# A change to a kernel

A Trainium2 kernel in raw Bass for eight cores. Each change is traced through the code before it is run; then its result is given, and at the end why.

## The inputs

From the reference program:

~~~python
D_MODEL = 1024
BATCH = 1
SEQ = 256
DEPTH = 1
PLE_DIM = 256
MOBA_HEADS = 8
MOBA_HEAD_DIM = 64
MOBA_BLOCK = 256
MOBA_TOPK = 3
MOBA_Q_CHUNK = 32
ROPE_THETA = 500000.0
PARTIAL_ROT = MOBA_HEAD_DIM // 4
MOBA_W = MOBA_HEADS * MOBA_HEAD_DIM
MLA_HEADS = 8
MLA_Q_LORA = 512
MLA_KV_LORA = 256
MLA_NOPE = 64
MLA_ROPE = 32
MLA_V = 64
MLA_QK = MLA_NOPE + MLA_ROPE
MLA_ROPE_THETA = 10000.0
ATTN_Q_BLOCK = 128
PEER_HEADS = 8
PEER_N_KEYS = 128
PEER_N_EXPERTS = PEER_N_KEYS * PEER_N_KEYS
PEER_KEY_DIM = 256
PEER_TOPK = 16
PEER_TOKEN_CHUNK = 128
N_BRANCH = 2
IN_SPLITS = [MOBA_W, 2 * MOBA_W, 3 * MOBA_W, 3 * MOBA_W + MLA_Q_LORA,
             3 * MOBA_W + MLA_Q_LORA + MLA_KV_LORA,
             3 * MOBA_W + MLA_Q_LORA + MLA_KV_LORA + MLA_ROPE,
             3 * MOBA_W + MLA_Q_LORA + MLA_KV_LORA + MLA_ROPE + D_MODEL]
IN_COLS = 3 * MOBA_W + MLA_Q_LORA + MLA_KV_LORA + MLA_ROPE + N_BRANCH * D_MODEL
DEEPNORM_ALPHA = (2.0 * DEPTH) ** 0.25
NEG_INF = -1e30
def setup_inputs(seed: int = 0) -> dict:
    key = jax.random.key(seed)
    ks = jax.random.split(key, 24)
    f32 = jnp.float32
    L, D = DEPTH, D_MODEL
    def nrm(k, shape, scale):
        return jax.random.normal(k, shape, f32) * scale
    return {
        "x": nrm(ks[0], (BATCH, SEQ, D), 1.0),
        "p": nrm(ks[1], (DEPTH, BATCH, SEQ, PLE_DIM), 1.0),
        "w_in": nrm(ks[2], (L, D, IN_COLS), D ** -0.5),
        "b_gates": nrm(ks[3], (L, N_BRANCH, D), 0.02),
        "mla_q_norm": 1.0 + nrm(ks[4], (L, MLA_Q_LORA), 0.02),
        "w_q_up": nrm(ks[5], (L, MLA_Q_LORA, MLA_HEADS * MLA_QK), MLA_Q_LORA ** -0.5),
        "mla_kv_norm": 1.0 + nrm(ks[6], (L, MLA_KV_LORA), 0.02),
        "w_kv_up": nrm(ks[7], (L, MLA_KV_LORA, MLA_HEADS * (MLA_NOPE + MLA_V)), MLA_KV_LORA ** -0.5),
        "w_branch_moba": nrm(ks[8], (L, MOBA_W, D), MOBA_W ** -0.5),
        "w_branch_mla": nrm(ks[9], (L, MLA_HEADS * MLA_V, D), (MLA_HEADS * MLA_V) ** -0.5),
        "w_out": nrm(ks[10], (L, D, D), D ** -0.5 * DEEPNORM_BETA),
        "ln1_g": 1.0 + nrm(ks[11], (L, D), 0.02),
        "ln1_b": nrm(ks[12], (L, D), 0.02),
        "peer_w_q": nrm(ks[13], (L, D, PEER_HEADS * PEER_KEY_DIM), D ** -0.5),
        "peer_sub_keys": nrm(ks[14], (L, PEER_HEADS, 2, PEER_N_KEYS, PEER_KEY_DIM // 2), (PEER_KEY_DIM // 2) ** -0.5),
        "peer_u": nrm(ks[15], (L, PEER_N_EXPERTS, D), D ** -0.5),
        "peer_v": nrm(ks[16], (L, PEER_N_EXPERTS, D), DEEPNORM_BETA),
        "w_ple_proj": nrm(ks[17], (L, PLE_DIM, D), PLE_DIM ** -0.5 * DEEPNORM_BETA),
        "w_ple_gate": nrm(ks[18], (L, D, D), D ** -0.5),
        "b_ple_gate": nrm(ks[19], (L, D), 0.02),
        "ln2_g": 1.0 + nrm(ks[20], (L, D), 0.02),
        "ln2_b": nrm(ks[21], (L, D), 0.02),
    }
def setup_inputs(seed=0):
    import zlib
    import numpy as np
    out = dict(_drawn_inputs(seed))
    spreads = {}
    factors = {'b_gates': 8.0,
     'mla_q_norm': 7.383,
     'mla_kv_norm': 5.68,
     'b_ple_gate': 30.446,
     'ln2_g': 8.792,
     'ln2_b': 8.126}
    for name, (base, spread) in spreads.items():
        noise = np.random.default_rng([zlib.crc32(name.encode()), seed]).standard_normal(out[name].shape)
        drawn = base * np.exp(spread * noise) if base else spread * noise
        out[name] = __import__('jax').numpy.asarray(drawn.astype(out[name].dtype))
    for name, factor in factors.items():
        out[name] = (out[name] * factor).astype(out[name].dtype)
    return out
~~~

## The kernel

This version passes the check below. Parts that the changes do not touch are left out, as marked.

~~~python
from contextlib import ExitStack
import numpy as np
import concourse.bass as bass
from concourse import mybir
CORES = 8
P = 128
D = 1024
T = 256
NT = T // P
KD = D // P
TC = T // CORES
Q = P // TC
DQ = D // Q
KQ = DQ // P
H = 8
DH = 64
ROT = DH // 4
QLORA, KVLORA, ROPE = 512, 256, 32
DQK = DH + ROPE
W = H * DH
Q0, K0, V0, CQ0, CKV0 = 0, W, 2 * W, 3 * W, 3 * W + QLORA
GATE0 = CKV0 + KVLORA + ROPE
CKR = KVLORA + ROPE
KL, KK, KW = QLORA // P, KVLORA // P, W // P
PH, NK, DKH, TK = 8, 128, 128, 16
HP = 2 * PH
HQ = HP // Q
PLE = 256
KP = PLE // P
EXPERTS = NK * NK
GATHERS = PH * TK // Q
SLOTS = 8
LATE = 2
PLE_EARLY = 3
WE = 4
ROUTE_BANKS = ((4, 5, 6), (0, 1, 3))
ALPHA = 2.0 ** 0.25
LN_EPS, RMS_EPS = 1e-5, 1e-6
NEG = -1e30
LOWEST = -3.0e38
F32 = mybir.dt.float32
U32 = mybir.dt.uint32
ALU = mybir.AluOpType
ACT = mybir.ActivationFunctionType
AX_X = mybir.AxisListType.X
C_ID, C_TOK, C_IOTA, C_POS, C_ROPE = 0, P, P + TC, P + TC + TK, P + TC + TK + 1
ROPE_W = 2 * ROT + 2 * ROPE
OWN = NT
C_QN = C_ROPE + (NT + 1) * ROPE_W
C_KVN = C_QN + KL
C_P = C_KVN + KK
C_COLS = C_P + KP * TC
R_GATE, R_LN1, R_PLE, R_LN2 = 0, 2, 4, 5
ROWS = 7
R_POS, R_SEL = ROWS * DQ, ROWS * DQ + T
ROW_CHUNKS = R_SEL // 512
KB = 1024
class Steps:
    def __init__(self, sem):
        self.sem = sem
        self.n = 0
    def done(self, ins):
        ins.then_inc(self.sem, 1)
        self.n += 1
    def wait(self, eng):
        eng.wait_ge(self.sem, self.n)
def memory(nc):
    m = {}
    base = -(-nc.sbuf_base // 32) * 32
    def put(name, shape, off, dt=F32):
        m[name] = nc.alloc_sbuf_tensor_at(name, shape, dt, offset=base + off)
        return off + -(-int(np.prod(shape[1:])) * 4 // 32) * 32
# ... lines 73 to 76 left out
    assert o <= b
    put("w_br", [P, 2, KW, D], a)
    put("pwq1", [P, KD, D], a)
    o = put("w_q", [P, KD, W], b)
    o = put("w_cq", [P, KD, QLORA], o)
    assert o <= c
    put("w_gate1", [P, KD, D], b)
    put("pwq0", [P, KD, D], b)
    o = put("w_q_up", [P, KL, H * DQK], c)
    o = put("w_kv_up", [P, KK, 2 * W], o)
    assert o <= d
    o = put("subk", [P, HP, NK], c)
    put("w_ple_proj", [P, KP, D], o)
    put("w_gate0", [P, KD, D], d)
    put("w_out", [P, KD, D], d)
    put("w_ple_gate", [P, KD, D], d)
    for s in range(SLOTS):
        half = SLOTS // 2
        put(f"uv{s}", [P, 2 * D], (b if s < half else a) + s % half * 2 * D * 4)
    o = put("consts", [P, C_COLS], d + 32 * KB)
    o = put("rows", [P, ROWS, DQ], o)
    o = put("mask", [P, T], o)
    o = put("x_own", [P, DQ], o)
    o = put("select", [P, Q, Q, TC], o)
    o = put("avg", [P, P], o)
# ... lines 102 to 155 left out
    assert t <= o
    o = put("y", [P, 2, P], o)
    o = put("yT", [P, 2, P], o)
    o = put("sig", [P, 2, DQ], o)
    o = put("mergedT", [P, KQ, P], o)
    o = put("z", [P, DQ], o)
    o = put("h", [P, DQ], o)
    o = put("hT", [P, KQ, P], o)
    assert base + o <= nc.sbuf_usable_end, (base + o, nc.sbuf_usable_end)
    return m
PIECES = {"xT": 4, "w_ckv": 4, "rows4": 1, "consts": 1, "w_k": 2, "w_q": 1, "w_v": 2, "w_cq": 1, "w_kv_up": 1, "w_q_up": 1,
          "w_gate0": 1, "w_gate1": 1, "w_br": 2, "w_out": 4, "subk": 1, "pwq0": 4, "pwq1": 4, "w_ple_gate": KD,
          "w_ple_proj": KP}
SIGNALS = (
    "rows_full rows_ready x_own_full x_own_ready ckv_full k_full q_full cq_full cq_mean_full v_full ckvT_full krT_full kT_full qT_full cqT_full qup_full knT_full "
    "vm_full gate_full qmT_full scores_full probsT_full y_full yT_full branch_full mergedT_full mix_full mean_full "
    "var_full hT_full hrep_full pq_full pqT_full sims_full proj_full rT_full logits_full mean2_full var2_full "
    "ckv_squared cq_squared k_copied q_copied cq_copied krT_ready kT_ready qz_ready v_ready knT_ready vm_ready "
    "qm_split sig_ready probs_ready probsT_ready yT_ready mergedT_ready hT_ready hrep_ready pq_ready pqT_ready "
    "ckv_root cq_root std_ready std2_ready centred centred2 gate_exp gelu_ready ple_sig rT_even rT_odd "
    "zeroed consts_made ckv_ready k_roped q_roped ckvT_ready cqT_ready qm_roped nmax_ready gate_biased y_ready merged_ready "
    "mean_part var_part h_ready experts_ready gate_in dot_ready diag_ready r_ready mean2_part var2_part out_ready "
    "late_experts_ready out_written values_done dve_step").split()
def rope(nc, dve, dv, src, dst, tmp, table, heads, rot, done):
    half = rot // 2
    cos = table[:, 0:rot].unsqueeze(1).to_broadcast([P, heads, rot])
    sin = table[:, rot:2 * rot].unsqueeze(1).to_broadcast([P, heads, rot])
    a, b = (tmp[:, i, 0:heads * rot].rearrange("p (h d) -> p h d", d=rot) for i in range(2))
    dv.done(nc.vector.tensor_tensor(a, src, cos, ALU.mult))
    dv.done(nc.vector.tensor_tensor(b[:, :, 0:half], src[:, :, half:rot], sin[:, :, 0:half], ALU.mult))
    dv.done(nc.vector.tensor_tensor(b[:, :, half:rot], src[:, :, 0:half], sin[:, :, half:rot], ALU.mult))
    dv.wait(dve)
    done.done(nc.vector.tensor_tensor(dst, a, b, ALU.add))
    done.wait(dve)
def program(nc, io):
    m = memory(nc)
    ident = m["consts"][:, C_ID:C_ID + P]
    tok = m["consts"][:, C_TOK:C_TOK + TC]
    iota16 = m["consts"][:, C_IOTA:C_IOTA + TK]
    pT = m["consts"][:, C_P:C_P + KP * TC].rearrange("p (k t) -> p k t", k=KP)
    rows, small = m["rows"], m["small"]
    ss, rs = small[:, 0:NT], small[:, NT:2 * NT]
    cq_ss, cq_rs = small[:, 4:5], small[:, 5:6]
    mx, nmx, den, rden = (small[:, 8 + 4 * i:12 + 4 * i] for i in range(4))
    sums, squares, root = (small[:, 32 + 2 * i:34 + 2 * i] for i in range(3))
    r_sum = small[:, 38:39]
    nbest, total, inverse = small[:, 64:66], small[:, 66:68], small[:, 68:70]
    warm, rms_eps, ln_eps = small[:, 70:72], small[:, 72:73], small[:, 73:74]
    with ExitStack() as ctx:
        ps = [ctx.enter_context(nc.psum_tensor(f"bank{b}", [P, 512], F32)) for b in range(8)]
        s = {n: ctx.enter_context(nc.semaphore(n)) for n in SIGNALS}
        loaded = {n: [ctx.enter_context(nc.semaphore(f"{n}_piece{i}_in")) for i in range(count)] for n, count in PIECES.items()}
        v_in = [ctx.enter_context(nc.semaphore(f"late_v{i}_in")) for i in range(LATE)]
        uv_in = [ctx.enter_context(nc.semaphore(f"uv_slot{i}_in")) for i in range(SLOTS)]
        block = ctx.enter_context(nc.Block())
        def tile(bank, c, a, b):
            return ps[bank][c * TC:(c + 1) * TC, a:b]
        def cut(x, c):
            return x[:, c * TC:(c + 1) * TC]
        def arrived(eng, name, k=0):
            steps = m[name].shape[1] // PIECES[name]
            if k % steps == 0:
                eng.wait_ge(loaded[name][k // steps], 16)
        @block.sync
        def _(sp):
            def load(name, pieces=None):
                steps = m[name].shape[1] // PIECES[name]
                for i in range(PIECES[name]) if pieces is None else pieces:
                    k = slice(i * steps, (i + 1) * steps)
                    sp.dma_start(m[name][:, k], io[name][:, k]).then_inc(loaded[name][i], 16)
            for i in range(PIECES["xT"]):
                load("xT", [i])
                load("w_ckv", [i])
            for name in ("rows4", "consts", "w_k", "w_q", "w_cq", "w_v", "w_kv_up", "w_q_up", "w_gate0"):
                load(name)
            sp.wait_ge(s["cq_full"], 1)
            load("w_gate1")
            sp.wait_ge(s["v_full"], 1)
            load("w_br")
            sp.wait_ge(s["gate_full"], 1)
            load("w_out")
            sp.wait_ge(s["gate_full"], 2)
            load("pwq0")
            sp.wait_ge(s["qup_full"], 1)
            sp.wait_ge(s["vm_full"], NT)
            load("subk")
            sp.wait_ge(s["branch_full"], 2)
            load("pwq1")
            sp.wait_ge(s["mix_full"], 1)
            load("w_ple_gate", range(PLE_EARLY))
            sp.wait_ge(s["out_ready"], 1)
            sp.dma_start(io["out"], m["y_out"][:]).then_inc(s["out_written"], 16)
            sp.wait_ge(s["out_written"], 16)
        @block.gpsimd
        def _(pool):
            def gather(dst, table, index, arrived):
                pool.indirect_dma_start(out=dst, out_offset=None, in_=table, in_offset=bass.IndirectOffsetOnAxis(ap=index, axis=0)
                                        ).then_inc(arrived, 16)
            for g in range(GATHERS - LATE):
                if g % TK == 0:
                    pool.wait_ge(s["experts_ready"], g // TK + 1)
                if g >= SLOTS:
                    pool.wait_ge(s["values_done"], g - SLOTS + 1)
                else:
                    pool.wait_ge(s["pq_full"], g // (SLOTS // 2) + 1)
                gather(m[f"uv{g % SLOTS}"][:], io["uv"], m["expert"][:, g:g + 1], uv_in[g % SLOTS])
            halves = io["uv"].rearrange("e (w d) -> (e w) d", w=2)
            pool.wait_ge(s["late_experts_ready"], 1)
            for w in range(2):
                for i in range(LATE):
                    g = GATHERS - LATE + i
                    pool.wait_ge(s["values_done"], g - SLOTS + 1)
                    gather(m[f"uv{g % SLOTS}"][:, w * D:(w + 1) * D], halves, m["half_row"][:, w, i:i + 1],
                           (uv_in[g % SLOTS], v_in[i])[w])
            for k in range(PLE_EARLY, KD):
                pool.dma_start(m["w_ple_gate"][:, k], io["w_ple_gate"][:, k]).then_inc(loaded["w_ple_gate"][k], 16)
            for k in range(KP):
                pool.dma_start(m["w_ple_proj"][:, k], io["w_ple_proj"][:, k]).then_inc(loaded["w_ple_proj"][k], 16)
        @block.tensor
        def _(pe):
            def all_tokens(name, bank, full):
                cols = m[name].shape[2]
                for k in range(KD):
                    arrived(pe, name, k)
                    for n in range(NT):
                        last = nc.tensor.matmul(ps[bank + n][:, 0:cols], m["xT"][:, k, n * P:(n + 1) * P],
                                                m[name][:, k, :], start=(k == 0), stop=(k == KD - 1))
                last.then_inc(full, 1)
            def quartered(bank, at, cols, stationary, name, first=True, part=None):
                w = m[name] if part is None else m[name][:, part]
                if part is not None:
                    arrived(pe, name, part)
                for k in range(w.shape[1]):
                    if part is None:
                        arrived(pe, name, k)
                    for c in range(Q):
                        last = nc.tensor.matmul(tile(bank, c, at, at + cols), stationary(k), w[:, k, c * cols:(c + 1) * cols],
                                                start=(first and k == 0), stop=(k == w.shape[1] - 1))
                return last
            def turn(bank, at, x, width=P):
                return nc.tensor.transpose(ps[bank][0:width, at:at + P], x, ident)
# ... lines 297 to 306 left out
            for i in range(ROW_CHUNKS):
                nc.tensor.matmul(ps[4 + i][:, :], m["rows4"][:, R_SEL:R_SEL + P], m["rows4"][:, i * 512:(i + 1) * 512],
                                 start=True, stop=True).then_inc(s["rows_full"], 1)
            all_tokens("w_k", 2, s["k_full"])
            arrived(pe, "consts")
# ... lines 312 to 323 left out
            last.then_inc(s["krT_full"], 1)
            quartered(6, 0, P, own, "w_q").then_inc(s["q_full"], 1)
            pe.wait_ge(s["x_own_ready"], 1)
            quartered(7, 0, P, own, "w_cq").then_inc(s["cq_full"], 1)
            for n in range(NT):
                pe.wait_ge(s["k_roped"], n + 1)
# ... lines 330 to 338 left out
            pe.wait_ge(s["cq_squared"], 1)
            nc.tensor.matmul(ps[3][:, 0:1], m["avg"][:], cq_ss, start=True, stop=True).then_inc(s["cq_mean_full"], 1)
            arrived(pe, "w_kv_up")
            pe.wait_ge(s["ckvT_ready"], 1)
# ... lines 343 to 381 left out
            for b in range(2):
# ... lines 383 to 386 left out
                last.then_inc(s["probsT_full"], 1)
            quartered(3, 0, DQ, own, "w_gate1").then_inc(s["gate_full"], 1)
            for b, values in enumerate(("v", "vm")):
                pe.wait_ge(s["probsT_ready"], b + 1)
# ... lines 391 to 400 left out
            for b in range(2):
                pe.wait_ge(s["yT_ready"], b + 1)
                quartered(4 + b, 0, DQ, lambda k: cut(m["yT"][:, b, :], k), "w_br", part=b).then_inc(s["branch_full"], 1)
            pe.wait_ge(s["merged_ready"], 1)
            for i in range(KQ):
                last = turn(6, i * P, m["z"][:, i * P:(i + 1) * P])
            last.then_inc(s["mergedT_full"], 1)
            pe.wait_ge(s["mergedT_ready"], 1)
            quartered(7, 0, DQ, of("mergedT"), "w_out").then_inc(s["mix_full"], 1)
            pe.wait_ge(s["mean_part"], 1)
            nc.tensor.matmul(ps[0][:, 0:1], m["avg"][:], sums[:, 0:1], start=True, stop=True).then_inc(s["mean_full"], 1)
            pe.wait_ge(s["var_part"], 1)
            nc.tensor.matmul(ps[0][:, 2:3], m["avg"][:], squares[:, 0:1], start=True, stop=True).then_inc(s["var_full"], 1)
            pe.wait_ge(s["h_ready"], 1)
            for i in range(KQ):
                last = turn(1, i * P, m["h"][:, i * P:(i + 1) * P])
            last.then_inc(s["hT_full"], 1)
            def repeat(c):
                nc.tensor.matmul(ps[(2, 7)[c // 2]][:, c % 2 * DQ:(c % 2 + 1) * DQ], m["select"][:, c].rearrange("p j t -> p (j t)"),
                                 m["h"][:], start=True, stop=True).then_inc(s["hrep_full"], 1)
            repeat(0)
            pe.wait_ge(s["hT_ready"], 1)
            for e, (pq, turned, sims) in enumerate(ROUTE_BANKS):
                quartered(pq, 0, 2 * DKH, of("hT"), f"pwq{e}").then_inc(s["pq_full"], 1)
                pe.wait_ge(s["pq_ready"], e + 1)
                for i in range(2):
# ... lines 427 to 442 left out
            for g in range(GATHERS):
                pe.wait_ge(s["diag_ready"], g + 1)
                if g >= GATHERS - LATE:
                    pe.wait_ge(v_in[g - GATHERS + LATE], 16)
                for c in range(Q):
                    last = nc.tensor.matmul(tile(7, c, 0, DQ), m["w_diag"][:, g % WE, :],
                                            m[f"uv{g % SLOTS}"][:, D + c * DQ:D + (c + 1) * DQ],
                                            start=(g == 0), stop=(g == GATHERS - 1))
                last.then_inc(s["values_done"], 1)
            pe.wait_ge(s["r_ready"], 1)
            for i in range(KQ):
                turn((1, 5)[i], 0, m["r"][:, i * P:(i + 1) * P]).then_inc(s["rT_full"], 1)
            pe.wait_ge(s["rT_even"], 1)
            pe.wait_ge(s["rT_odd"], 1)
            quartered(4, 0, DQ, of("rT"), "w_ple_gate", first=False).then_inc(s["logits_full"], 1)
            quartered(2, 0, DQ, lambda k: pT[:, k, :], "w_ple_proj").then_inc(s["proj_full"], 1)
            nc.tensor.matmul(ps[0][:, 0:1], m["avg"][:], r_sum, start=True, stop=False)
            pe.wait_ge(s["mean2_part"], 1)
            nc.tensor.matmul(ps[0][:, 0:1], m["avg"][:], sums[:, 1:2], start=False, stop=True).then_inc(s["mean2_full"], 1)
            pe.wait_ge(s["var2_part"], 1)
            nc.tensor.matmul(ps[0][:, 2:3], m["avg"][:], squares[:, 1:2], start=True, stop=True).then_inc(s["var2_full"], 1)
        @block.scalar
        def _(act):
            def copy(dst, src):
                return nc.scalar.activation(dst, src, ACT.Copy)
            def spread(i, z, centred, var_part, var_full, std_ready):
                nc.scalar.activation(warm[:, 0:1], ident[:, 0:1], ACT.Sqrt)
                act.wait_ge(centred, 1)
                nc.scalar.activation(m["squared"][:], z, ACT.Square, accum_out=squares[:, i:i + 1]).then_inc(var_part, 1)
                act.wait_ge(var_full, 1)
                nc.scalar.activation(root[:, i:i + 1], ps[0][:, 2:3], ACT.Sqrt, bias=ln_eps).then_inc(std_ready, 1)
            act.wait_ge(s["ckv_full"], 1)
            for n in range(NT):
                nc.scalar.activation(m["sig"][:, n, :], ps[n][:, 0:KVLORA], ACT.Square,
                                     accum_out=ss[:, n:n + 1]).then_inc(s["ckv_squared"], 1)
            act.wait_ge(s["zeroed"], 1)
            act.wait_ge(s["ckv_squared"], NT)
            nc.scalar.activation(rs, ss, ACT.Sqrt, bias=rms_eps, scale=1.0 / KVLORA).then_inc(s["ckv_root"], 1)
            for i in range(ROW_CHUNKS):
                act.wait_ge(s["rows_full"], i + 1)
# ... lines 483 to 493 left out
            act.wait_ge(s["cq_full"], 1)
            nc.scalar.activation(m["z"][:, 0:P], ps[7][:, 0:P], ACT.Square, accum_out=cq_ss).then_inc(s["cq_squared"], 1)
            copy(m["cq"][:], ps[7][:, 0:P]).then_inc(s["cq_copied"], 1)
            for n in range(NT):
# ... lines 498 to 508 left out
            act.wait_ge(s["cq_mean_full"], 1)
            nc.scalar.activation(cq_rs, ps[3][:, 0:1], ACT.Sqrt, bias=rms_eps, scale=float(D) / QLORA).then_inc(s["cq_root"], 1)
            for i in range(2):
                act.wait_ge(s["knT_full"], i + 1)
# ... lines 513 to 521 left out
            for i in range(4):
                act.wait_ge(s["nmax_ready"], i + 1)
                nc.scalar.activation(m["probs"][:, i, :], m["probs"][:, i, :], ACT.Exp, bias=nmx[:, i:i + 1],
                                     accum_out=den[:, i:i + 1]).then_inc(s["probs_ready"], 1)
            for b in range(2):
                act.wait_ge(s["probsT_full"], b + 1)
# ... lines 528 to 548 left out
            for e in range(2):
                last = nc.scalar.activation(m["ex"][:, e, :], m["best"][:, e, :], ACT.Exp, bias=nbest[:, e:e + 1],
                                            accum_out=total[:, e:e + 1])
            last.then_inc(s["gate_exp"], 1)
            for g in range(GATHERS):
                act.wait_ge(s["dot_ready"], g + 1)
                nc.scalar.activation(m["act_gelu"][:, g:g + 1], m["act"][:, g:g + 1], ACT.Gelu).then_inc(s["gelu_ready"], 1)
            nc.scalar.activation(warm[:, 1:2], ident[:, 0:1], ACT.Sigmoid)
            act.wait_ge(s["rT_full"], 1)
            copy(m["rT"][:, 0, :], ps[1][:, 0:P]).then_inc(s["rT_even"], 1)
            act.wait_ge(s["logits_full"], 1)
            nc.scalar.activation(m["ple"][:], ps[4][:, 0:DQ], ACT.Sigmoid).then_inc(s["ple_sig"], 1)
            spread(1, m["z2"][:], s["centred2"], s["var2_part"], s["var2_full"], s["std2_ready"])
        @block.vector
        def _(dve):
            dv = Steps(s["dve_step"])
            ckv_ready, k_roped, q_roped, qm_roped = (Steps(x) for x in (s["ckv_ready"], s["k_roped"], s["q_roped"], s["qm_roped"]))
            def table(which, rot):
                o = C_ROPE + which * ROPE_W + (0 if rot == ROT else 2 * ROT)
                return m["consts"][:, o:o + 2 * rot]
            def scale_and_shift(i, z, gain, std_ready, out, done):
                dv.done(nc.vector.tensor_tensor(out, z, rows[:, gain, :], ALU.mult))
                dve.wait_ge(std_ready, 1)
                dv.done(nc.vector.reciprocal(root[:, i:i + 1], root[:, i:i + 1]))
                dv.wait(dve)
                nc.vector.scalar_tensor_tensor(out=out, in0=out, scalar=root[:, i:i + 1], in1=rows[:, gain + 1, :],
                                               op0=ALU.mult, op1=ALU.add).then_inc(done, 1)
            nc.vector.memset(rms_eps, RMS_EPS)
            nc.vector.memset(ln_eps, LN_EPS)
# ... lines 578 to 582 left out
            nc.vector.tensor_scalar(m["avg"][:].rearrange("p (j t) -> p j t", j=Q), tok.unsqueeze(1).to_broadcast([P, Q, TC]),
                                    1.0 / D, None, ALU.mult)
            dve.wait_ge(s["rows_ready"], ROW_CHUNKS)
            nc.vector.tensor_scalar(m["mask"][:], ps[3 + ROW_CHUNKS][:, R_POS % 512:R_POS % 512 + T],
                                    m["consts"][:, C_POS:C_POS + 1], NEG, ALU.is_gt, ALU.mult).then_inc(s["consts_made"], 1)
            dve.wait_ge(s["ckv_root"], 1)
            dv.done(nc.vector.reciprocal(rs, rs))
            dv.wait(dve)
            for n in range(NT):
                dv.done(nc.vector.tensor_scalar(m["ckv"][:, n, 0:KVLORA], ps[n][:, 0:KVLORA], rs[:, n:n + 1], None, ALU.mult))
# ... lines 593 to 599 left out
            nc.vector.tensor_tensor(m["ckvT"][:], ps[0][:, :].rearrange("p (k t) -> p k t", t=T),
                                    m["consts"][:, C_KVN:C_KVN + KK].unsqueeze(2).to_broadcast([P, KK, T]),
                                    ALU.mult).then_inc(s["ckvT_ready"], 1)
            dve.wait_ge(s["q_copied"], 1)
            x = m["q"][:].rearrange("p (h d) -> p h d", d=DH)[:, :, 0:ROT]
            rope(nc, dve, dv, x, x, m["rope_tmp"], table(OWN, ROT), 2, ROT, q_roped)
            dve.wait_ge(s["cq_root"], 1)
            dv.done(nc.vector.reciprocal(cq_rs, cq_rs))
            dve.wait_ge(s["cqT_full"], 1)
            nc.vector.tensor_tensor(m["cqT"][:].rearrange("p (c t) -> p c t", c=Q),
                                    ps[7][:, P:2 * P].rearrange("p (c t) -> p c t", c=Q),
                                    m["consts"][:, C_QN:C_QN + KL].unsqueeze(2).to_broadcast([P, KL, TC]),
                                    ALU.mult).then_inc(s["cqT_ready"], 1)
            dv.wait(dve)
            dve.wait_ge(s["qup_full"], 1)
            qm_roped.done(nc.vector.tensor_scalar(m["qm"][:], ps[7][:, 2 * P:2 * P + 2 * DQK], cq_rs, None, ALU.mult))
            qm_roped.wait(dve)
            x = m["qm"][:, P:2 * DQK].rearrange("p (e d) -> p e d", e=2)
            rope(nc, dve, dv, x, x, m["rope_tmp"], table(OWN, ROPE), 2, ROPE, qm_roped)
            for i in range(4):
                b, e = divmod(i, 2)
                dve.wait_ge(s["scores_full"], b + 1)
                dv.done(nc.vector.tensor_tensor_reduce(
                    out=m["probs"][:, i, :], in0=ps[4 + b][:, e * T:(e + 1) * T], in1=m["mask"][:],
                    scale=(DH ** -0.5, DQK ** -0.5)[b], scalar=LOWEST, op0=ALU.add, op1=ALU.max, accum_out=mx[:, i:i + 1]))
                dv.wait(dve)
                nc.vector.tensor_scalar(nmx[:, i:i + 1], mx[:, i:i + 1], -1.0, None, ALU.mult).then_inc(s["nmax_ready"], 1)
            dve.wait_ge(s["gate_full"], 1)
            nc.vector.tensor_tensor(m["sig"][:, 0, :], ps[2][:, 0:DQ], rows[:, R_GATE, :], ALU.add).then_inc(s["gate_biased"], 1)
            dve.wait_ge(s["probs_ready"], 4)
            dv.done(nc.vector.reciprocal(rden, den))
            dv.wait(dve)
            for b in range(2):
                dve.wait_ge(s["y_full"], b + 1)
                for e in range(2):
                    i = 2 * b + e
                    nc.vector.tensor_scalar(m["y"][:, b, e * DH:(e + 1) * DH], ps[b][:, e * DH:(e + 1) * DH],
                                            rden[:, i:i + 1], None, ALU.mult).then_inc(s["y_ready"], 1)
            dve.wait_ge(s["gate_full"], 2)
            nc.vector.tensor_tensor(m["sig"][:, 1, :], ps[3][:, 0:DQ], rows[:, R_GATE + 1, :], ALU.add).then_inc(s["gate_biased"], 1)
# ... lines 640 to 652 left out
            def top16(pairs):
                for src, _, vals, _ in pairs:
                    dv.done(nc.vector.max(vals[:, 0:8], src))
                dv.wait(dve)
                for src, rest, vals, idx in pairs:
                    dv.done(nc.vector.match_replace(rest, vals[:, 0:8], src, LOWEST))
                    dv.done(nc.vector.max_index(idx[:, 0:8], vals[:, 0:8], src))
                dv.wait(dve)
                for _, rest, vals, _ in pairs:
                    dv.done(nc.vector.max(vals[:, 8:16], rest))
                dv.wait(dve)
                for _, rest, vals, idx in pairs:
                    dv.done(nc.vector.max_index(idx[:, 8:16], vals[:, 8:16], rest))
                dv.wait(dve)
            for e in range(2):
                dve.wait_ge(s["sims_full"], e + 1)
# ... lines 669 to 673 left out
                dv.done(nc.vector.tensor_tensor(m["cand"][:, e, :].rearrange("p (a b) -> p a b", a=TK),
                                                m["topv"][:, 2 * e, :].unsqueeze(2).to_broadcast(grid),
                                                m["topv"][:, 2 * e + 1, :].unsqueeze(1).to_broadcast(grid), ALU.add))
                dv.wait(dve)
                top16([(m["cand"][:, e, :], m["cand2"][:, e, :], m["best"][:, e, :], m["bpos"][:, e, :])])
                dv.done(nc.vector.tensor_scalar(m["bab"][:, e, 0, :], m["bpos"][:, e, :], 4, None, ALU.logical_shift_right))
                dv.done(nc.vector.tensor_scalar(m["bab"][:, e, 1, :], m["bpos"][:, e, :], TK - 1, None, ALU.bitwise_and))
                dv.wait(dve)
                dv.done(nc.vector.tensor_copy(m["babf"][:, e], m["bab"][:, e]))
                dv.wait(dve)
                eq = m["eq"][:, e]
                dv.done(nc.vector.tensor_tensor(
                    eq, m["babf"][:, e].rearrange("p s k -> p (s k)").unsqueeze(2).to_broadcast([P, 2 * TK, TK]),
                    iota16.unsqueeze(1).to_broadcast([P, 2 * TK, TK]), ALU.is_equal))
                dv.wait(dve)
                eq4 = eq.rearrange("p (s k) a -> p s k a", s=2)
                dv.done(nc.vector.tensor_tensor(eq4, eq4, m["topf"][:, two, :].unsqueeze(2).to_broadcast([P, 2, TK, TK]),
                                                ALU.mult))
                dv.wait(dve)
                dv.done(nc.vector.tensor_reduce(m["key"][:, e].rearrange("p s k -> p (s k)"), eq, AX_X, ALU.add))
                dv.wait(dve)
                nc.vector.scalar_tensor_tensor(out=m["expert"][:, e * TK:(e + 1) * TK], in0=m["key"][:, e, 0, :],
                                               scalar=float(NK), in1=m["key"][:, e, 1, :], op0=ALU.mult,
                                               op1=ALU.add).then_inc(s["experts_ready"], 1)
            last = slice(TK - LATE, TK)
            dv.done(nc.vector.scalar_tensor_tensor(out=m["expert_last"][:], in0=m["key"][:, 1, 0, last], scalar=float(NK),
                                                   in1=m["key"][:, 1, 1, last], op0=ALU.mult, op1=ALU.add))
            dv.wait(dve)
            dv.done(nc.vector.tensor_scalar(m["half_row"][:, 0, :], m["expert_last"][:], 2.0, None, ALU.mult))
            nc.vector.tensor_scalar(m["half_row"][:, 1, :], m["expert_last"][:], 2.0, 1.0, ALU.mult,
                                    ALU.add).then_inc(s["late_experts_ready"], 1)
            nc.vector.tensor_scalar(nbest, m["best"][:, :, 0], -1.0, None, ALU.mult).then_inc(s["gate_in"], 1)
            dve.wait_ge(s["gate_exp"], 1)
            dv.done(nc.vector.reciprocal(inverse, total))
            dv.wait(dve)
            for e in range(2):
                dv.done(nc.vector.tensor_scalar(m["gates"][:, e * TK:(e + 1) * TK], m["ex"][:, e, :], inverse[:, e:e + 1],
                                                None, ALU.mult))
            dv.wait(dve)
            def diagonal(g):
                dve.wait_ge(s["gelu_ready"], g + 1)
                if g >= WE:
                    dve.wait_ge(s["values_done"], g - WE + 1)
                nc.vector.tensor_scalar(m["w_diag"][:, g % WE, :], tok, m["act_gelu"][:, g:g + 1], m["gates"][:, g:g + 1],
                                        ALU.mult, ALU.mult).then_inc(s["diag_ready"], 1)
            dve.wait_ge(s["hrep_ready"], 2)
            for g in range(GATHERS):
                dve.wait_ge(uv_in[g % SLOTS], 16 * (g // SLOTS + 1))
                u = m[f"uv{g % SLOTS}"][:, 0:D]
                nc.vector.scalar_tensor_tensor(out=u, in0=u, scalar=1.0, in1=m["h_rep"][:], op0=ALU.mult, op1=ALU.mult,
                                               accum_out=m["act"][:, g:g + 1]).then_inc(s["dot_ready"], 1)
                if g:
                    diagonal(g - 1)
            diagonal(GATHERS - 1)
            dve.wait_ge(s["values_done"], GATHERS)
            nc.vector.scalar_tensor_tensor(out=m["r"][:], in0=m["h"][:], scalar=ALPHA, in1=ps[7][:, 0:DQ],
                                           op0=ALU.mult, op1=ALU.add, accum_out=r_sum).then_inc(s["r_ready"], 1)
            dve.wait_ge(s["rT_full"], 2)
            nc.vector.tensor_copy(m["rT"][:, 1, :], ps[5][:, 0:P]).then_inc(s["rT_odd"], 1)
            dve.wait_ge(s["proj_full"], 1)
            dve.wait_ge(s["ple_sig"], 1)
            nc.vector.scalar_tensor_tensor(out=m["z2"][:], in0=m["ple"][:], scalar=1.0, in1=ps[2][:, 0:DQ], op0=ALU.mult,
                                           op1=ALU.mult, accum_out=sums[:, 1:2]).then_inc(s["mean2_part"], 1)
            dve.wait_ge(s["mean2_full"], 1)
            nc.vector.scalar_tensor_tensor(out=m["z2"][:], in0=m["z2"][:], scalar=ps[0][:, 0:1], in1=m["r"][:],
                                           op0=ALU.subtract, op1=ALU.add).then_inc(s["centred2"], 1)
            dve.wait_ge(s["centred2"], 1)
            scale_and_shift(1, m["z2"][:], R_LN2, s["std2_ready"], m["y_out"][:], s["out_ready"])
def token_order(core):
    return np.roll(np.arange(T), -core * TC)
def constants(core):
    c = np.zeros((P, C_P), np.float32)
    c[:, C_ID:C_ID + P] = np.eye(P, dtype=np.float32)
    order = token_order(core)
    own = np.tile(order[:TC], Q)
    c[:, C_POS] = own
    c[:, C_TOK:C_TOK + TC] = np.tile(np.eye(TC, dtype=np.float32), (Q, 1))
    c[:, C_IOTA:C_IOTA + TK] = np.arange(TK)
    for n, pos in enumerate([order[:P], order[P:], own]):
        o = C_ROPE + n * ROPE_W
        for rot, theta in ((ROT, 500000.0), (ROPE, 10000.0)):
            inv = np.power(np.float32(theta), -np.arange(0, rot, 2, dtype=np.float32) / np.float32(rot))
            ang = pos.astype(np.float32)[:, None] * inv[None, :].astype(np.float32)
            cos, sin = np.cos(ang), np.sin(ang)
            c[:, o:o + 2 * rot] = np.concatenate([cos, cos, -sin, sin], axis=1)
            o += 2 * rot
    return c
def kernel(**inputs):
    import concourse.bacc as bacc
    from concourse.bass_utils import run_bass_kernel_spmd
    i = {k: np.asarray(v) for k, v in inputs.items()}
    def tall(w):
        return w.reshape(-1, P, w.shape[1]).transpose(1, 0, 2)
    x, w_in = i["x"][0], i["w_in"][0]
    q_up = i["w_q_up"][0].reshape(QLORA, Q, 2, DQK)
    q_up = np.concatenate([q_up[..., :DH].reshape(QLORA, Q, 2 * DH), q_up[..., DH:].reshape(QLORA, Q, 2 * ROPE)], axis=2)
    kv_up = i["w_kv_up"][0].reshape(KVLORA, H, 2, DH).transpose(0, 2, 1, 3)
    pwq = tall(i["peer_w_q"][0]).reshape(P, KD, Q, 2, 2 * DKH)
    row = [i["b_gates"][0][0], i["b_gates"][0][1]] + [i[n][0] for n in ("ln1_g", "ln1_b", "b_ple_gate", "ln2_g", "ln2_b")]
    shared = {
        "w_ckv": tall(w_in[:, CKV0:CKV0 + CKR]),
        "w_k": tall(w_in[:, K0:K0 + W]),
        "w_q": tall(w_in[:, Q0:Q0 + W]),
        "w_cq": tall(w_in[:, CQ0:CQ0 + QLORA]),
        "w_v": tall(w_in[:, V0:V0 + W]),
        "w_gate0": tall(w_in[:, GATE0:GATE0 + D]),
        "w_gate1": tall(w_in[:, GATE0 + D:GATE0 + 2 * D]),
        "w_q_up": tall(q_up.reshape(QLORA, H * DQK)),
        "w_kv_up": tall(kv_up.reshape(KVLORA, 2 * W)),
        "w_br": np.stack([tall(i["w_branch_moba"][0]), tall(i["w_branch_mla"][0])], axis=1),
        "w_out": tall(i["w_out"][0]),
        "pwq0": pwq[:, :, :, 0].reshape(P, KD, D),
        "pwq1": pwq[:, :, :, 1].reshape(P, KD, D),
        "subk": i["peer_sub_keys"][0].reshape(HP, NK, DKH).transpose(2, 0, 1),
        "w_ple_proj": tall(i["w_ple_proj"][0]),
        "w_ple_gate": tall(i["w_ple_gate"][0]),
        "uv": np.concatenate([i["peer_u"][0], i["peer_v"][0]], axis=1),
    }
    rows = np.stack(row).reshape(ROWS, Q, DQ).transpose(1, 0, 2).reshape(Q, ROWS * DQ)
    groups = np.repeat(np.eye(Q, dtype=np.float32), TC, axis=1)
    norms = [i["mla_q_norm"][0].reshape(KL, P).T, i["mla_kv_norm"][0].reshape(KK, P).T]
    shared = {n: np.ascontiguousarray(a) for n, a in shared.items()}
    feeds = []
    for core in range(CORES):
        t = slice(core * TC, (core + 1) * TC)
        const = constants(core)
        const[:, C_QN:C_P] = np.concatenate(norms, axis=1)
        own = {"xT": tall(x[token_order(core)].T),
               "consts": np.concatenate([const, tall(i["p"][0, 0][t].T).reshape(P, KP * TC)], axis=1),
               "rows4": np.concatenate([rows, np.tile(token_order(core).astype(np.float32), (Q, 1)), groups], axis=1)}
# ... lines 804 to 806 left out
    for name, a in feeds[0].items():
        io[name[:-len("_dram")]] = nc.dram_tensor(name, a.shape, mybir.dt.from_np(a.dtype), kind="ExternalInput").ap()
    io["out"] = nc.dram_tensor("out_dram", (P, DQ), F32, kind="ExternalOutput").ap()
# ... lines 810 to 814 left out
~~~

## The check

Each version is built for the chip and then run in the instruction-level simulator with its race detector on. The run must end, and the outputs must be finite and agree with the reference within bounds. A version can fail by a data race, a semaphore race, a deadlock, NaN or inf, wrong values, a read of memory that it has not written, or a refusal by the build. The simulator fills memory that was never written with NaN and refuses most reads of bytes that still belong to an earlier tile. The race detector takes semaphore waits and drains, with what follows from them, as order. Queue order serves between TensorE's matmuls and transposes, except in the row-tile case below; on another engine it does not order a compute instruction's write after an earlier compute instruction's read, whatever the distance. It also counts as data races, when nothing orders them, two engines on one PSUM bank and 32-partition quadrant, reads included; two matmuls from different row tiles of one tiling mode into one bank and quadrant; and two Pool instructions in which different Q7 cores both read or both write the same 16 partitions, the cores being counted from each operand's start partition. A wait on an engine's compute instruction covers its earlier compute instructions. Most reads of SBUF or PSUM bytes last written under another tensor's name are refused, padding included.

## Change 1, to the kernel above

~~~diff
--- before.py
+++ after.py
@@ -33,6 +33,8 @@
 LATE = 2
 PLE_EARLY = 3
 WE = 4
+HALVES = 2
+HC = DQ // HALVES
 ROUTE_BANKS = ((4, 5, 6), (0, 1, 3))
 ALPHA = 2.0 ** 0.25
 LN_EPS, RMS_EPS = 1e-5, 1e-6
@@ -86,7 +88,7 @@
     o = put("w_kv_up", [P, KK, 2 * W], o)
     assert o <= d
     o = put("subk", [P, HP, NK], c)
-    put("w_ple_proj", [P, KP, D], o)
+    put("w_ple_proj", [P, HALVES * KP, Q * HC], o)
     put("w_gate0", [P, KD, D], d)
     put("w_out", [P, KD, D], d)
     put("w_ple_gate", [P, KD, D], d)
@@ -165,14 +167,14 @@
     return m
 PIECES = {"xT": 4, "w_ckv": 4, "rows4": 1, "consts": 1, "w_k": 2, "w_q": 1, "w_v": 2, "w_cq": 1, "w_kv_up": 1, "w_q_up": 1,
           "w_gate0": 1, "w_gate1": 1, "w_br": 2, "w_out": 4, "subk": 1, "pwq0": 4, "pwq1": 4, "w_ple_gate": KD,
-          "w_ple_proj": KP}
+          "w_ple_proj": HALVES * KP}
 SIGNALS = (
     "rows_full rows_ready x_own_full x_own_ready ckv_full k_full q_full cq_full cq_mean_full v_full ckvT_full krT_full kT_full qT_full cqT_full qup_full knT_full "
     "vm_full gate_full qmT_full scores_full probsT_full y_full yT_full branch_full mergedT_full mix_full mean_full "
     "var_full hT_full hrep_full pq_full pqT_full sims_full proj_full rT_full logits_full mean2_full var2_full "
     "ckv_squared cq_squared k_copied q_copied cq_copied krT_ready kT_ready qz_ready v_ready knT_ready vm_ready "
     "qm_split sig_ready probs_ready probsT_ready yT_ready mergedT_ready hT_ready hrep_ready pq_ready pqT_ready "
-    "ckv_root cq_root std_ready std2_ready centred centred2 gate_exp gelu_ready ple_sig rT_even rT_odd "
+    "ckv_root cq_root std_ready std2_ready centred bias2_ready gate_exp gelu_ready ple_sig rT_even rT_odd "
     "zeroed consts_made ckv_ready k_roped q_roped ckvT_ready cqT_ready qm_roped nmax_ready gate_biased y_ready merged_ready "
     "mean_part var_part h_ready experts_ready gate_in dot_ready diag_ready r_ready mean2_part var2_part out_ready "
     "late_experts_ready out_written values_done dve_step").split()
@@ -198,7 +200,7 @@
     cq_ss, cq_rs = small[:, 4:5], small[:, 5:6]
     mx, nmx, den, rden = (small[:, 8 + 4 * i:12 + 4 * i] for i in range(4))
     sums, squares, root = (small[:, 32 + 2 * i:34 + 2 * i] for i in range(3))
-    r_sum = small[:, 38:39]
+    sums2, squares2, mean_neg, var_bias = small[:, 74:76], small[:, 76:78], small[:, 78:79], small[:, 79:80]
     nbest, total, inverse = small[:, 64:66], small[:, 66:68], small[:, 68:70]
     warm, rms_eps, ln_eps = small[:, 70:72], small[:, 72:73], small[:, 73:74]
     with ExitStack() as ctx:
@@ -269,7 +271,7 @@
                            (uv_in[g % SLOTS], v_in[i])[w])
             for k in range(PLE_EARLY, KD):
                 pool.dma_start(m["w_ple_gate"][:, k], io["w_ple_gate"][:, k]).then_inc(loaded["w_ple_gate"][k], 16)
-            for k in range(KP):
+            for k in range(HALVES * KP):
                 pool.dma_start(m["w_ple_proj"][:, k], io["w_ple_proj"][:, k]).then_inc(loaded["w_ple_proj"][k], 16)
         @block.tensor
         def _(pe):
@@ -455,12 +457,22 @@
             pe.wait_ge(s["rT_even"], 1)
             pe.wait_ge(s["rT_odd"], 1)
             quartered(4, 0, DQ, of("rT"), "w_ple_gate", first=False).then_inc(s["logits_full"], 1)
-            quartered(2, 0, DQ, lambda k: pT[:, k, :], "w_ple_proj").then_inc(s["proj_full"], 1)
-            nc.tensor.matmul(ps[0][:, 0:1], m["avg"][:], r_sum, start=True, stop=False)
-            pe.wait_ge(s["mean2_part"], 1)
-            nc.tensor.matmul(ps[0][:, 0:1], m["avg"][:], sums[:, 1:2], start=False, stop=True).then_inc(s["mean2_full"], 1)
-            pe.wait_ge(s["var2_part"], 1)
-            nc.tensor.matmul(ps[0][:, 2:3], m["avg"][:], squares[:, 1:2], start=True, stop=True).then_inc(s["var2_full"], 1)
+            for i in range(HALVES):
+                for k in range(KP):
+                    arrived(pe, "w_ple_proj", i * KP + k)
+                    for c in range(Q):
+                        last = nc.tensor.matmul(tile(2, c, i * HC, (i + 1) * HC), pT[:, k, :],
+                                                m["w_ple_proj"][:, i * KP + k, c * HC:(c + 1) * HC],
+                                                start=(k == 0), stop=(k == KP - 1))
+                last.then_inc(s["proj_full"], 1)
+            for i in range(HALVES):
+                pe.wait_ge(s["mean2_part"], i + 1)
+                last = nc.tensor.matmul(ps[0][:, 0:1], m["avg"][:], sums2[:, i:i + 1], start=(i == 0), stop=(i == HALVES - 1))
+            last.then_inc(s["mean2_full"], 1)
+            for i in range(HALVES):
+                pe.wait_ge(s["var2_part"], i + 1)
+                last = nc.tensor.matmul(ps[3][:, 0:1], m["avg"][:], squares2[:, i:i + 1], start=(i == 0), stop=(i == HALVES - 1))
+            last.then_inc(s["var2_full"], 1)
         @block.scalar
         def _(act):
             def copy(dst, src):
@@ -558,7 +570,15 @@
             copy(m["rT"][:, 0, :], ps[1][:, 0:P]).then_inc(s["rT_even"], 1)
             act.wait_ge(s["logits_full"], 1)
             nc.scalar.activation(m["ple"][:], ps[4][:, 0:DQ], ACT.Sigmoid).then_inc(s["ple_sig"], 1)
-            spread(1, m["z2"][:], s["centred2"], s["var2_part"], s["var2_full"], s["std2_ready"])
+            nc.scalar.activation(warm[:, 0:1], ident[:, 0:1], ACT.Sqrt)
+            for i in range(HALVES):
+                half = slice(i * HC, (i + 1) * HC)
+                act.wait_ge(s["mean2_part"], i + 1)
+                nc.scalar.activation(m["squared"][:, half], m["z2"][:, half], ACT.Square,
+                                     accum_out=squares2[:, i:i + 1]).then_inc(s["var2_part"], 1)
+            act.wait_ge(s["bias2_ready"], 1)
+            act.wait_ge(s["var2_full"], 1)
+            nc.scalar.activation(root[:, 1:2], ps[3][:, 0:1], ACT.Sqrt, bias=var_bias).then_inc(s["std2_ready"], 1)
         @block.vector
         def _(dve):
             dv = Steps(s["dve_step"])
@@ -727,18 +747,31 @@
             diagonal(GATHERS - 1)
             dve.wait_ge(s["values_done"], GATHERS)
             nc.vector.scalar_tensor_tensor(out=m["r"][:], in0=m["h"][:], scalar=ALPHA, in1=ps[7][:, 0:DQ],
-                                           op0=ALU.mult, op1=ALU.add, accum_out=r_sum).then_inc(s["r_ready"], 1)
+                                           op0=ALU.mult, op1=ALU.add).then_inc(s["r_ready"], 1)
             dve.wait_ge(s["rT_full"], 2)
             nc.vector.tensor_copy(m["rT"][:, 1, :], ps[5][:, 0:P]).then_inc(s["rT_odd"], 1)
-            dve.wait_ge(s["proj_full"], 1)
             dve.wait_ge(s["ple_sig"], 1)
-            nc.vector.scalar_tensor_tensor(out=m["z2"][:], in0=m["ple"][:], scalar=1.0, in1=ps[2][:, 0:DQ], op0=ALU.mult,
-                                           op1=ALU.mult, accum_out=sums[:, 1:2]).then_inc(s["mean2_part"], 1)
+            dve.wait_ge(s["r_ready"], 1)
+            for i in range(HALVES):
+                half = slice(i * HC, (i + 1) * HC)
+                dve.wait_ge(s["proj_full"], i + 1)
+                dv.done(nc.vector.tensor_tensor(m["z2"][:, half], m["ple"][:, half], ps[2][:, half], ALU.mult))
+                dv.wait(dve)
+                nc.vector.scalar_tensor_tensor(out=m["z2"][:, half], in0=m["z2"][:, half], scalar=1.0, in1=m["r"][:, half],
+                                               op0=ALU.mult, op1=ALU.add, accum_out=sums2[:, i:i + 1]).then_inc(s["mean2_part"], 1)
             dve.wait_ge(s["mean2_full"], 1)
-            nc.vector.scalar_tensor_tensor(out=m["z2"][:], in0=m["z2"][:], scalar=ps[0][:, 0:1], in1=m["r"][:],
-                                           op0=ALU.subtract, op1=ALU.add).then_inc(s["centred2"], 1)
-            dve.wait_ge(s["centred2"], 1)
-            scale_and_shift(1, m["z2"][:], R_LN2, s["std2_ready"], m["y_out"][:], s["out_ready"])
+            dv.done(nc.vector.tensor_scalar(mean_neg, ps[0][:, 0:1], -1.0, None, ALU.mult))
+            dv.wait(dve)
+            nc.vector.scalar_tensor_tensor(out=var_bias, in0=ps[0][:, 0:1], scalar=mean_neg, in1=ln_eps, op0=ALU.mult,
+                                           op1=ALU.add).then_inc(s["bias2_ready"], 1)
+            dve.wait_ge(s["mean2_part"], HALVES)
+            dv.done(nc.vector.scalar_tensor_tensor(out=m["y_out"][:], in0=m["z2"][:], scalar=ps[0][:, 0:1], in1=rows[:, R_LN2, :],
+                                                   op0=ALU.subtract, op1=ALU.mult))
+            dve.wait_ge(s["std2_ready"], 1)
+            dv.done(nc.vector.reciprocal(root[:, 1:2], root[:, 1:2]))
+            dv.wait(dve)
+            nc.vector.scalar_tensor_tensor(out=m["y_out"][:], in0=m["y_out"][:], scalar=root[:, 1:2], in1=rows[:, R_LN2 + 1, :],
+                                           op0=ALU.mult, op1=ALU.add).then_inc(s["out_ready"], 1)
 def token_order(core):
     return np.roll(np.arange(T), -core * TC)
 def constants(core):
@@ -769,6 +802,7 @@
     q_up = np.concatenate([q_up[..., :DH].reshape(QLORA, Q, 2 * DH), q_up[..., DH:].reshape(QLORA, Q, 2 * ROPE)], axis=2)
     kv_up = i["w_kv_up"][0].reshape(KVLORA, H, 2, DH).transpose(0, 2, 1, 3)
     pwq = tall(i["peer_w_q"][0]).reshape(P, KD, Q, 2, 2 * DKH)
+    ple_proj = tall(i["w_ple_proj"][0]).reshape(P, KP, Q, HALVES, HC).transpose(0, 3, 1, 2, 4)
     row = [i["b_gates"][0][0], i["b_gates"][0][1]] + [i[n][0] for n in ("ln1_g", "ln1_b", "b_ple_gate", "ln2_g", "ln2_b")]
     shared = {
         "w_ckv": tall(w_in[:, CKV0:CKV0 + CKR]),
@@ -785,7 +819,7 @@
         "pwq0": pwq[:, :, :, 0].reshape(P, KD, D),
         "pwq1": pwq[:, :, :, 1].reshape(P, KD, D),
         "subk": i["peer_sub_keys"][0].reshape(HP, NK, DKH).transpose(2, 0, 1),
-        "w_ple_proj": tall(i["w_ple_proj"][0]),
+        "w_ple_proj": ple_proj.reshape(P, HALVES * KP, Q * HC),
         "w_ple_gate": tall(i["w_ple_gate"][0]),
         "uv": np.concatenate([i["peer_u"][0], i["peer_v"][0]], axis=1),
     }
~~~

### Trace

1. The diff, in order.
   - Constants: `HALVES = 2`, `HC = DQ // HALVES` = 256 // 2 = 128.
   - Memory: `w_ple_proj` becomes [P, 4, 512].
   - `PIECES["w_ple_proj"]` goes from 2 to 4, and in `SIGNALS` `centred2` is replaced by `bias2_ready`.
   - Small slots: `r_sum` (38) is gone. `sums2` 74:76, `squares2` 76:78, `mean_neg` 78 and `var_bias` 79 are new.
   - Pool: four projection DMAs instead of two.
   - TensorE: the projection goes into bank 2 in two column groups with one `proj_full` increment each. The mean goes to bank 0 column 0 from two `sums2` columns. The mean square goes to bank 3 column 0.
   - ScalarE: `spread(1, ...)` is replaced by two half `Square` instructions and a biased `Sqrt`.
   - VectorE: a half loop builds z2 = ple*proj + r, followed by mean, bias, normalise and output.
   - Host: `w_ple_proj` is reordered to (half, k, quarter, HC).

2. Space and semaphores. `w_ple_proj` was KP*D = 2*1024 floats and is now 4*512 = 2048 floats, so it takes the same bytes. `small` is allocated in left-out lines, so whether it is 80 columns wide cannot be shown here. Semaphores: `SIGNALS` keeps its count of 98, the pieces sum to 47, and `v_in` and `uv_in` add 2 + 8, giving 155. That is under the 256 on the core, of which some are reserved.

3. Does the host layout match the reads? `tall(...)` gives [P, KP, D], reshaped to (P, KP, Q, HALVES, HC) and transposed (0,3,1,2,4) to (P, half, k, c, col). Flattened, row i*KP+k holds c*HC+col. The matmul reads `[:, i * KP + k, c * HC:(c + 1) * HC]`, which is columns c*256 + i*128 + col of the original. It writes `tile(2, c, i * HC, (i + 1) * HC)`, partitions 32c..32c+31 and columns i*128... This agrees with the quartered layout of `ple` and `r`.

4. Arrival waits. In `arrived(pe, "w_ple_proj", i * KP + k)`, steps = 4 // 4 = 1, so the pieces waited are 0, 1, 2, 3. Pool's loop `for k in range(HALVES * KP)` raises each to 16 after one DMA. Every row is covered before its read.

5. Accumulation bits in bank 2. For i=0: k=0 has start=True on the four quadrants, and k=1 adds and ends. For i=1: k=0 with start=True clears the bank's bits on each quadrant, but the Trainium skill's PSUM page says that bits are cleared and not data. Group 0 has no matmul left to come, so columns 0:128 keep their sums. Values stand.

6. Who touches bank 2 while the second group is written? TensorE order:
   - i=0: eight matmuls into bank 2 columns 0:128, `last.then_inc(s["proj_full"], 1)` giving 1;
   - i=1: waits for pieces 2 and 3 only, then eight matmuls into bank 2 columns 128:256, giving `proj_full` = 2.
   
   VectorE, first trip: `dve.wait_ge(s["proj_full"], i + 1)` is a wait for 1, then `tensor_tensor(m["z2"][:, half], m["ple"][:, half], ps[2][:, half], ALU.mult)` reads bank 2 columns 0:128 on all four quadrants.

7. Does another wait order that read with the i=1 matmuls? VectorE's last waits before this one are these:
   - `rT_full` 2 and `r_ready` 1, both before the projection;
   - `ple_sig` 1, raised by ScalarE after `logits_full`, which TensorE raises before its first projection matmul.
   
   None of them needs `proj_full` = 2. In the other direction, TensorE's first wait on VectorE's half is `pe.wait_ge(s["mean2_part"], i + 1)`, which comes after the entire projection loop. The i=1 matmuls have no wait on VectorE at all. The VectorE read of half 0 and the TensorE writes of half 1 are therefore unordered, in one bank and on every quadrant. Disjoint columns do not help: the PSUM page states that a different address in the same bank and quadrant still collides. The removed code waited for the whole `proj_full` before its only read.

8. Second trip. `proj_full` 2 comes after all matmuls into bank 2, and no later matmul targets it, so the half 1 read is ordered. Only trip 0 is exposed.

9. Banks 0 and 3. The mean group of two matmuls ends before `mean2_full`, and VectorE reads `ps[0][:, 0:1]` after that wait. The mean square sits in bank 3, so no matmul enters bank 0 while VectorE reads it for `mean_neg`, `var_bias` and `y_out`. ScalarE reads bank 3 after `var2_full`. Bank 3's prior use was routing, and its results feed the gathers, which finished before `values_done` reached its final value.

10. SBUF dependencies. `z2` half i is written, `dv.wait(dve)` follows, and it is updated with `mean2_part` = i+1. ScalarE waits i+1 and reads only that half, while VectorE's next trip writes the other half. `y_out` reads z2 after `mean2_part` 2. `var_bias` waits for `mean_neg` through `dv.wait`, and ScalarE waits for `bias2_ready`. The `reciprocal` on `root` follows `std2_ready`, and the final instruction waits through `dv.wait`, which also covers `y_out`. All of these close.

11. Deadlock and values. TensorE waits `mean2_part` 1, 2 after `proj_full` 2. VectorE needs `proj_full` 1, 2 and `ple_sig`. ScalarE needs `mean2_part` 1, 2, then `bias2_ready`, which needs `mean2_full`. There is no cycle. `squares2` sums through `avg` (1/D) to E[z²], and bias = -mean² + eps, so the root is that of var + eps. For z2 of ordinary size and small mean, fp32 loses little. VectorE operands: each instruction has at most one PSUM tensor. In `var_bias` it is in0, and the scalar and in1 are both SBUF from partition 0.

12. Weighing. One definite fault is found: bank 2 is read by VectorE after `proj_full` 1 with TensorE's second group unordered against it. Since the missing order is structural, it exists on every schedule. The width of `small` is unseen and is the only competing risk. The forecast is a data race by PSUM bank conflict on bank 2.

Verdict before the run: it fails with a data race (chance of passing: 4 in 100).

### Result

The version failed with a data race.

~~~text
PsumBankConflict: PSUM bank conflict (core 0): DVE READ(bank2) and the earlier PE WRITE(bank2) both use PSUM bank 2, partitions 0-31, and nothing orders them: the earlier instruction is PE instruction #635 and engine DVE is only synchronized with PE instructions through #634.
Prior Instruction I-1095 :  PE Matmult wait:S[w_ple_proj_piece2_in]>=16 out=[dt.float32@bank2_set+128:[[512, 32], [1, 128]]] in=[dt.float32@w_ple_proj_61_set+1024:[[2048, 128], [1, 128]], dt.float32@consts_73_set+471:[[535, 128], [1, 32]]] start_tensor_calc=True stop_tensor_calc=False tile_size=(128, 32) tile_position=(0, 0) 
Current Instruction I-1652 : DVE TensorTensor wait:S[proj_full]>=1 out=[dt.float32@z2_127_set:[[256, 128], [1, 128]]] in=[dt.float32@ple_125_set:[[256, 128], [1, 128]], dt.float32@bank2_set:[[512, 128], [1, 128]]] op=AluOpType.mult  update:S[dve_step]++1
~~~

## Trying a fix

Steps 6 and 7 found this fault: DVE I-1652, released by `proj_full` 1 (PE through #634), reads bank 2 beside PE #635, the i=1 group's first matmul. Half 1 needs another bank; bank 5 is provably free after `rT_odd`, and the overlap stays.

~~~diff
--- before.py
+++ after.py
@@ -462,5 +462,5 @@
                     arrived(pe, "w_ple_proj", i * KP + k)
                     for c in range(Q):
-                        last = nc.tensor.matmul(tile(2, c, i * HC, (i + 1) * HC), pT[:, k, :],
+                        last = nc.tensor.matmul(tile((2, 5)[i], c, i * HC, (i + 1) * HC), pT[:, k, :],
                                                 m["w_ple_proj"][:, i * KP + k, c * HC:(c + 1) * HC],
                                                 start=(k == 0), stop=(k == KP - 1))
@@ -756,5 +756,5 @@
                 half = slice(i * HC, (i + 1) * HC)
                 dve.wait_ge(s["proj_full"], i + 1)
-                dv.done(nc.vector.tensor_tensor(m["z2"][:, half], m["ple"][:, half], ps[2][:, half], ALU.mult))
+                dv.done(nc.vector.tensor_tensor(m["z2"][:, half], m["ple"][:, half], ps[(2, 5)[i]][:, half], ALU.mult))
                 dv.wait(dve)
                 nc.vector.scalar_tensor_tensor(out=m["z2"][:, half], in0=m["z2"][:, half], scalar=1.0, in1=m["r"][:, half],
~~~

VectorE reads bank 2 only after its last matmul, while TensorE fills bank 5, whose earlier reader is VectorE's own `rT` copy; TensorE waits for that copy through `rT_odd`. The half 1 read waits for `proj_full` 2. Each first matmul keeps start=True, so old contents of bank 5 do not enter the sum. No count or space total changes. What remains is the unseen width of `small` and a second fault hidden in the new tail, both judged small. Chance of passing: 89 in 100.

The patched version passed the check.

The run confirms that the conflict is gone and that nothing behind it fails the check; it was not run on a chip. The patch cures the fault: the second group writes bank 5 while VectorE may read bank 2. It keeps the overlap and every other part of the change, and only occupies bank 5 as well for that group. Bank 1, released by `rT_even`, would do as well.

## Why change 1 failed

The rule comes from both the check's text and the Trainium skill's PSUM page: two engines may not use one bank and quadrant unordered, even at disjoint columns. The original was protected by one `proj_full`, raised after its whole projection and awaited before its only read.

A chip can be harmed: by the PSUM page, overlapping accesses raise `PSUM_COLLISION` and colliding reads mostly return wrong data. Whether they overlap depends on timing; not run.

The trace in hindsight. Steps 6 and 7 decided it, and step 8 rightly limited the exposure to the first trip.

Step 6 is wrong in one detail of order: the wait for piece 3 comes between the fourth and fifth matmul of the second group, not before all eight. Nothing turns on it.

The width of `small` rested on left-out lines. So did step 9's account of bank 3, whose routing readers are partly left out. The patched version keeps the columns up to 79, the host layout, the biased root and bank 3, so its pass settles those doubts for the check. Step 12's claim that the fault exists on every schedule holds for the missing order; an actual overlap on a chip depends on timing.

To carry over. When one matmul phase is split so that another engine reads the first part early, check whether TensorE's next part writes the same PSUM bank and quadrant before any wait on that reader; separate columns do not separate them.
